# A change to a kernel

A Trainium2 kernel in Tile for eight cores. Each change is traced through the code before it is run; then its result is given, and at the end why.

## The inputs

From the reference program:

~~~python
D_MODEL = 2048
BATCH = 1
SEQ = 256
DEPTH = 1
DEEPNORM_ALPHA = (2.0 * DEPTH) ** 0.25
DEEPNORM_BETA = (8.0 * DEPTH) ** -0.25
LN_EPS = 1e-5
RMS_EPS = 1e-6
ROPE_THETA = 10000.0
NEG_INF = -1e30
Q_BLOCK = 128
D_FF = 5632
FFN_RES_WEIGHT = 0.5
MLA_HEADS = 8
MLA_Q_RANK = 512
MLA_KV_RANK = 256
MLA_NOPE_DIM = 128
MLA_ROPE_DIM = 64
MLA_V_DIM = 128
NSA_HEADS = 8
NSA_KV_HEADS = 2
NSA_HEAD_DIM = 128
NSA_GROUP = NSA_HEADS // NSA_KV_HEADS
CMP_BLOCK = 32
CMP_STRIDE = 16
CMP_HIDDEN = 256
SEL_BLOCK = 64
SEL_TOPK = 16
WINDOW = 512
N_BRANCH = 3
FORCE_BONUS = 1e4
MIX_WIDTH = MLA_HEADS * MLA_V_DIM + NSA_HEADS * NSA_HEAD_DIM
NSA_KV_WIDTH = NSA_KV_HEADS * NSA_HEAD_DIM
IN_SIZES = (MLA_Q_RANK, MLA_KV_RANK, MLA_ROPE_DIM, NSA_HEADS * NSA_HEAD_DIM,
            NSA_KV_WIDTH, NSA_KV_WIDTH, NSA_KV_WIDTH, NSA_KV_WIDTH, NSA_KV_WIDTH, NSA_KV_WIDTH,
            N_BRANCH * NSA_HEADS)
IN_COLS = sum(IN_SIZES)
kernel_name = "hybrid_mla_nsa_macaron_deepnorm"
~~~

The reference program's inputs, by name, type and shape, before any split over the cores:

~~~text
x: bfloat16 [1, 256, 2048]
ffn1_w_gate: bfloat16 [1, 2048, 5632]
ffn1_w_up: bfloat16 [1, 2048, 5632]
ffn1_w_down: bfloat16 [1, 5632, 2048]
ln1_g: bfloat16 [1, 2048]
ln1_b: bfloat16 [1, 2048]
w_in: bfloat16 [1, 2048, 3416]
mla_q_norm_g: bfloat16 [1, 512]
mla_w_uq: bfloat16 [1, 512, 1536]
mla_kv_norm_g: bfloat16 [1, 256]
mla_w_ukv: bfloat16 [1, 256, 2048]
nsa_gate_b: bfloat16 [1, 24]
nsa_cmp_pe_k: bfloat16 [1, 32, 128]
nsa_cmp_w1_k: bfloat16 [1, 4096, 256]
nsa_cmp_w2_k: bfloat16 [1, 256, 128]
nsa_cmp_pe_v: bfloat16 [1, 32, 128]
nsa_cmp_w1_v: bfloat16 [1, 4096, 256]
nsa_cmp_w2_v: bfloat16 [1, 256, 128]
w_out: bfloat16 [1, 2048, 2048]
ln2_g: bfloat16 [1, 2048]
ln2_b: bfloat16 [1, 2048]
ffn2_w_gate: bfloat16 [1, 2048, 5632]
ffn2_w_up: bfloat16 [1, 2048, 5632]
ffn2_w_down: bfloat16 [1, 5632, 2048]
ln3_g: bfloat16 [1, 2048]
ln3_b: bfloat16 [1, 2048]
~~~

## The kernel

This version passes the check below. Parts that the changes do not touch are left out, as marked.

~~~python
import contextlib
import ml_dtypes
import numpy as np
from concourse import mybir, bass
import concourse.tile as tile
AX = ("core_a", "core_b", "hbm")
BF = mybir.dt.bfloat16
F32 = mybir.dt.float32
AF = mybir.ActivationFunctionType
OP = mybir.AluOpType
AXX = mybir.AxisListType.X
ALL = [list(range(8))]
ALPHA = 2.0 ** 0.25
NEG = -1e30
def input_shard_spec():
    col = (None, None, AX)
    return {
        "ffn1_w_gate": col, "ffn1_w_up": col, "ffn1_w_down": (None, AX, None),
        "ffn2_w_gate": col, "ffn2_w_up": col, "ffn2_w_down": col,
        "mla_w_uq": col, "mla_w_ukv": col, "w_out": col,
        "ln3_g": (None, AX), "ln3_b": (None, AX),
    }
# ... lines 23 to 25 left out
    def cs(d):
        half = d // 2
        inv = np.float32(10000.0) ** (-np.arange(half, dtype=np.float32) * np.float32(2.0 / d))
        ang = inv[:, None] * pos[None, :]
        c, sn = np.cos(ang), np.sin(ang)
        return np.concatenate([c, c], 0), np.concatenate([sn, -sn], 0)
# ... lines 32 to 53 left out
def kernel(tc, ins, outs):
    nc = tc.nc
    pe, act, dve, pool, sp = nc.tensor, nc.scalar, nc.vector, nc.gpsimd, nc.sync
    SYNC = mybir.DependencyInfo(mybir.DependencyClass.Sync, mybir.DependencyReason.DATA)
# ... lines 58 to 61 left out
    def load(dst, src, after=None, eng=None):
        d = (eng or sp).dma_start(out=dst, in_=src)
        if after is not None:
            tc.add_manual_dep(d.ins, after.ins.name, SYNC, reason="pace the load")
        return d
    with tc.sbuf_pool(name="sb", bufs=1) as sb, tc.psum_pool(name="ps", bufs=1) as pp, \
            tc.sbuf_pool(name="wk", bufs=1) as wk:
        def T(shape, dt=BF, name=None, tag=None, bufs=1):
            return sb.tile(shape, dt, name=name, tag=tag or name, bufs=bufs)
        def W(shape, dt=BF, name=None, tag=None, bufs=2):
            return wk.tile(shape, dt, name=name, tag=tag or name, bufs=bufs)
        def PS(shape=(128, 512), dt=F32, tag="acc", bufs=6):
            return pp.tile(list(shape), dt, name=tag, tag=tag, bufs=bufs)
        def PM(shape=(128, 512), dt=F32):
            return PS(shape, dt, "mis", 2)
        xT = T([128, 16, 256], name="xT", tag="xT8")
        hgA = T([128, 8, 768], name="hgA")
        hgB = T([128, 8, 640], name="hgB")
        zg = T([128, 8, 2, 256], name="zg")
        sg1 = T([128, 9, 4], F32, name="sg1")
        sg2 = T([128, 9, 4], F32, name="sg2")
# ... lines 83 to 87 left out
        cG = T([128, 8, 60], name="cG")
        yG = hgB[:].rearrange("p r f -> p (r f)")[:, 0:4096].rearrange("p (j r f) -> p j r f", j=2, r=8)
        oG = yG
        og = zg
        xv = ins["x"][0]
        def gu_views(pre):
            return (ins[pre + "_w_gate"][0].rearrange("(k p) f -> p k f", p=128),
                    ins[pre + "_w_up"][0].rearrange("(k p) f -> p k f", p=128))
        def alloc_ffn(n):
            return dict(
                wA=T([128, 16, 2, 384], name="wA" + n, tag="wA"),
                wB=T([128, 16, 2, 320], name="wB" + n, tag="wB"),
                dD=T([128, 5, 2048], name="dD" + n, tag="dD"),
                dC=T([128, 8, 256], name="dC" + n, tag="dC"),
                wC=T([128, 16, 2, 64], name="wC" + n, tag="wC"))
# ... lines 103 to 106 left out
        def load_x(a, b, after=None):
            d = sp.dma_start(out=xT[:, a:b, :], in_=xv[:, 128 * a:128 * b], transpose=True)
            if after is not None:
                tc.add_manual_dep(d.ins, after.ins.name, SYNC, reason="pace the load")
        def load_B(f, gv, uv, k0, k1, after=None, eng=None):
            load(f["wB"][:, k0:k1, 0, :], gv[:, k0:k1, 384:704], after, eng)
            return load(f["wB"][:, k0:k1, 1, :], uv[:, k0:k1, 384:704], after, eng)
        def load_A(f, gv, uv, k0, k1, after=None, eng=None):
            load(f["wA"][:, k0:k1, 0, :], gv[:, k0:k1, 0:384], after, eng)
            return load(f["wA"][:, k0:k1, 1, :], uv[:, k0:k1, 0:384], after, eng)
        for a, b in ((0, 2), (2, 4)):
            load_x(a, b)
        load_A(f1, g1v, u1v, 0, 1, eng=act)
        load_A(f1, g1v, u1v, 1, 2, eng=act)
        for k in range(2, 8, 2):
            load_A(f1, g1v, u1v, k, k + 2, eng=act)
            load_B(f1, g1v, u1v, k - 2, k, eng=act)
        load_B(f1, g1v, u1v, 6, 8, eng=act)
        load_A(f1, g1v, u1v, 8, 10, eng=act)
        misc = T([128, 316], name="misc")
        rope = T([128, 4, 256], name="rope")
        sel = T([128, 3], name="sel")
        vecs = T([128, 128], name="vecs")
        pes = T([64, 128], name="pes")
        pp_id = pool.partition_id()
        gateb = T([128, 3], name="gateb")
        ln3g = T([128, 256], name="ln3g")
        ln3b = T([128, 256], name="ln3b")
        ident = misc[:, 0:128]
        causal = misc[:, 128:256]
        cadd = misc[:, 256:286].rearrange("p (t k) -> p t k", t=2)
        cmul = misc[:, 286:316].rearrange("p (t k) -> p t k", t=2)
        cos128, sin128 = rope[:, 0, :], rope[:, 1, :]
        cos64, sin64 = rope[0:64, 2, :], rope[0:64, 3, :]
        ones = T([128, 128], name="ones")
        dve.memset(ones[:], 1.0)
        wz = T([128, 256], name="wz")
        dve.memset(wz[:], 0.0)
        ones_d = T([128, 1], name="ones_d")
        dve.memset(ones_d[:], 1.0 / 2048)
        mhalf = T([128, 4], F32, name="mhalf")
        dve.memset(mhalf[:], -0.5)
        for t_, e_ in ((sg1, 1e-5), (sg2, 1e-5)):
            dve.memset(t_[:, 8, :], 0.0)
            dve.memset(t_[:, 8, 1:4:2], e_)
        dve.memset(sg3[:, :, 8, :], 0.0)
        dve.memset(sg3[:, :, 8, 2:3], 2048 * 4e-5)
        kc = T([128, 264], name="kc")
        dve.memset(kc[:, 256:264], 0.0)
        pv = dve.partition_id()
        recv = [hgA, hgB, zg, sg1, sg2, sg3, rG, cG]
        NS = 32
        pA = T([128, 16, 128], name="pA", tag="w4")
        pP = T([128, 16, 256], name="pP", tag="w8")
        pQ = T([128, 16, 128], name="pQ")
        wv = ins["w_in"][0].rearrange("(k p) f -> p k f", p=128)
        sid = sp.partition_id()
        a_col = sp.snap(sid * 128 + ((sid + 1) // 8) * 2392)
        p_col = sp.snap(1856 + (sid % 6) * 256)
        q_col = sp.snap(832 + sid * 128)
        l0 = sp.snap((sid % 4) * 1024)
        f2 = None
        g2v, u2v = gu_views("ffn2")
        JORD = [2 * r + j for j in range(2) for r in range(8)]
        ALLT = slice(0, 256)
        NSC = 128.0 ** -0.5
        with contextlib.ExitStack() as stack:
            stack.enter_context(tc.manual_schedule())
            def gather(dst, src, pat="R p f -> S p R f"):
                s = sems.pop(0)
                n = cc.remote_dma_broadcast_einops(dst, src, remote_sem=s, repeat=pat)
                cc.wait_inc(s, n, acquire=[dst])
            def a2a(dst, src, pat="R p S f -> S p R f"):
                s = sems.pop(0)
                n = cc.remote_dma_broadcast_einops(dst, src, remote_sem=s, rearrange=pat)
                cc.wait_inc(s, n, acquire=[dst])
            def preload(func):
                d = W([128, 1], F32, name="pre")
                act.activation(d[:], mhalf[:, 0:1], func)
            def warm(n, wt=None, start=True):
                if wt is None:
                    wt = PM()[:, 0:256]
                for _ in range(n):
                    r = pe.matmul(wt, lhsT=ones[:], rhs=wz[:], start=start, stop=True, skip_group_check=True)
                return r
            def small_products(ps, col, w, gb, k):
                pe.matmul(ps[:, 2 * col:2 * col + 2], lhsT=w, rhs=gb[:, k, :], start=(col == 0 and k == 0), stop=(k == 15),
                          skip_group_check=True)
            def up_A(p1, wA, k, rhs, first, last):
                for i in range(3):
                    for s in range(2):
                        r = pe.matmul(p1[i][:, 256 * s:256 * s + 256], lhsT=wA[:, k, s, 128 * i:128 * i + 128],
                                  rhs=rhs, start=(first and s == 0), stop=(last and s == 1), skip_group_check=True)
                return r
            def up_B(p2, wB, k, rhs, first, last):
                for i in range(2):
                    for s in range(2):
                        pe.matmul(p2[i][:, 256 * s:256 * s + 256], lhsT=wB[:, k, s, 128 * i:128 * i + 128],
                                  rhs=rhs, start=(first and s == 0), stop=(last and s == 1), skip_group_check=True)
            def up_C(p, wC, k, rhs, first, last):
                pe.matmul(p[:, 0:256], lhsT=wC[:, k].rearrange("p s f -> p (s f)"), rhs=rhs, start=first, stop=last)
            def copy_C(f):
                for c in range(4):
                    act.copy(f["wC"][:, 4 * c:4 * c + 4], f["wB"][:, 4 * c:4 * c + 4, :, 256:320])
            def glu(dst, gp, up, w=128):
                sg = W([128, 256], name="sg")
                act.activation(sg[0:w], gp, AF.Silu)
                for d, s in dst:
                    r = dve.tensor_tensor(d, up[:, s], sg[0:w, s], OP.mult)
                return r
            hA = T([128, 3, 256], name="hA1", tag="hA")
            hB = T([128, 2, 256], name="hB1", tag="hB")
            h5 = T([128, 256], name="h5")
            p1 = [PS() for _ in range(3)]
            warm(11)
            p2 = [PS() for _ in range(3)]
            def copy_C1(k):
                dve.tensor_copy(f1["wC"][:, k:k + 2], f1["wB"][:, k:k + 2, :, 256:320])
            def up_C1(k):
                up_C(p2[2], f1["wC"], k, xT[:, k, :], k == 0, k == 15)
            def up_A1(k):
                return up_A(p1, f1["wA"], k, xT[:, k, :], k == 0, k == 15)
            def up_B1(k):
                copy_C1(k)
                for kk in (k, k + 1):
                    up_B(p2, f1["wB"], kk, xT[:, kk, :], kk == 0, kk == 15)
# ... lines 233 to 261 left out
            for i in range(3):
                hA1 = glu([(hA[:, i, :], ALLT)], p1[i][:, 0:256], p1[i][:, 256:512])
            load(misc[:], misc_d[:, :], up5, pool)
            for n, nm in enumerate(("ln1_g", "ln1_b", "ln2_g", "ln2_b")):
# ... lines 266 to 269 left out
            load(pes[32:64, :], ins["nsa_cmp_pe_v"][0], up5, pool)
            cc = stack.enter_context(tc.collective(replica_groups=ALL, shared_outs=[t[:] for t in recv], sems=NS))
            sems = list(cc.sems)
            for k in range(8, 16, 2):
                act.copy(f1["wC"][:, k:k + 2], f1["wB"][:, k:k + 2, :, 256:320])
            for k in range(8, 16):
                up_B(p2, f1["wB"], k, xT[:, k, :], False, k == 15)
            for i in range(2):
                hB1 = glu([(hB[:, i, :], ALLT)], p2[i][:, 0:256], p2[i][:, 256:512])
            for k in range(8, 16):
                up_C1(k)
            glu([(h5[64 * u:64 * u + 64], ALLT) for u in range(2)], p2[2][0:64, 0:256], p2[2][64:128, 0:256], 64)
            preload(AF.Exp)
            ident32 = T([128, 128], F32, name="ident32")
# ... lines 284 to 299 left out
            own = T([128, 4, 2], F32, name="own")
            dve.tensor_copy(own[:], vq[:, :, bass.ds(2 * pv, 2)])
            gA = T([128, 1], F32, name="gA")
            gcol = dve.snap(pv + 64)
            dve.tensor_copy(gA[:], vT[:, bass.ds(gcol, 1)])
            aown = T([128, 4, 2], F32, name="aown")
            dve.tensor_scalar(aown[:], own[:], ALPHA, None, OP.mult)
            bown = T([128, 4, 2], F32, name="bown")
            dve.tensor_scalar(bown[:], own[:], 2 * ALPHA, None, OP.mult)
            xa1 = T([128, 2, 256], F32, name="xa1", tag="xa")
            dve.tensor_scalar(xa1[:], xT[:, bass.ds(2 * pv, 2), :], ALPHA, None, OP.mult)
            def pre_gain(xa, n, eng=dve):
                xg = T([128, 2, 256], F32, name="xg%d" % n, tag="xg")
                for j in range(2):
                    eng.tensor_scalar(xg[:, j, :], xa[:, j, :], own[:, 2 * n, j:j + 1], None, OP.mult)
                return xg
            xg1 = pre_gain(xa1, 0)
            hg1 = T([128, 2], F32, name="hg1")
            dve.tensor_scalar(hg1[:], own[:, 0, :], 0.5, None, OP.mult)
            load(pP[:], wv[:, :, bass.ds(p_col, 256)])
            wuq = T([128, 4, 192], name="wuq")
            wukv = T([128, 2, 256], name="wukv")
            w2 = T([128, 2, 2, 128], name="w2")
            def load_Q(a, b, after=None):
                return load(pQ[:, 4 * a:4 * b, :], wv[:, 4 * a:4 * b, bass.ds(q_col, 128)], after)
            load(sel[:], sel_d[:, :].rearrange("p (c b) -> p c b", b=3)[:, bass.ds(sid, 1), :])
            load(gateb[:], ins["nsa_gate_b"][0].rearrange("(b h) -> b h", h=8)[:, bass.ds(sid, 1)]
                 .rearrange("b h -> (b h)").partition_broadcast(128))
            load(wukv[:], ins["mla_w_ukv"][0].rearrange("(k p) f -> p k f", p=128))
            load_Q(0, 1)
            ys = T([128, 2, 8, 256], name="ys", tag="x8")
            def down1(bk, S, j, i, **flags):
                w = f1["dD"][:, i, 256 * S + 128 * j:256 * S + 128 * j + 128]
                pe.matmul(bk[S // 2][:, 256 * (S % 2):256 * (S % 2) + 256], lhsT=w, rhs=hA[:, i, :] if i < 3 else hB[:, i - 3, :],
                          skip_group_check=True, **flags)
            def down1_half(bk, j, first):
                for g in range(2):
                    for v in range(2):
                        for u in range(2):
                            pe.matmul(bk[2 * g + u][:, 256 * v:256 * v + 256],
                                      lhsT=f1["dC"][64 * u:64 * u + 64, 2 * g + v, 128 * j:128 * j + 128],
                                      rhs=h5[64 * u:64 * u + 64, :], start=(first and v == 0), stop=False, skip_group_check=True)
            def put(bk, S, j, ts=slice(0, 256)):
                if S % 2:
                    pv_ = bk[S // 2][:].rearrange("p (s f) -> p s f", s=2)
                    f = act.copy if S % 4 == 3 else dve.tensor_copy
                    return f(ys[:, j, S - 1:S + 1, ts], pv_[:, :, ts])
            def total(j, y, ts=slice(0, 256)):
                for r in range(8):
                    pe.matmul(y[:, ts], lhsT=ident, rhs=yG[:, j, r, ts], start=(r == 0 and ts.start == 0), stop=(r == 7),
                              skip_group_check=True)
            zq_i = []
            def send_z(y, j, ts, coef, xa, xg, cg, z, zs, zq=None):
                zi = dve.scalar_tensor_tensor(zs[:, j, ts], y[:, ts], cg[:, j:j + 1], xg[:, j, ts], OP.mult, OP.add)
                gather(zg[:, :, j, ts], zs[:, j, ts])
                dve.scalar_tensor_tensor(z[:, j, ts], y[:, ts], coef, xa[:, j, ts], OP.mult, OP.add)
                if zq is None:
                    zq = W([128, 2, 256], name="zq", tag="f1k", bufs=6)
                act.activation(zq[:, 1, ts], z[:, j, ts], AF.Square)
                zq_i.append(act.copy(zq[:, 0, ts], z[:, j, ts]))
                return zi, zq
            def add_stats(j, zq, stp):
                for s in (1, 0):
                    for t in range(2):
                        r = pe.matmul(stp[:, 2 * t + s:2 * t + s + 1], lhsT=zq[:, s, 128 * t:128 * t + 128], rhs=ones_d[:],
                                  start=(j == 0 and s == 1 and t == 0), stop=(j == 1), skip_group_check=True)
                return r
            TH = (slice(0, 128), slice(128, 256))
            bk = [PS() for _ in range(4)]
            for S in range(8):
                for i in range(3):
                    down1(bk, S, 0, i, start=(S % 2 == 0 and i == 0), stop=False)
            down1_half(bk, 0, False)
            for S in range(8):
                for i in range(3, 5):
                    down1(bk, S, 0, i, start=False, stop=(i == 4 and S % 2 == 1))
                pi = put(bk, S, 0)
            a2a(yG[:, 0], ys[:, 0])
            for c in range(0, 16, 8):
                load(pA[:, c:c + 8, :], wv[:, c:c + 8, bass.ds(a_col, 128)], pi)
            bk = [PS() for _ in range(4)]
            down1_half(bk, 1, True)
            z1 = T([128, 2, 256], F32, name="z1", tag="z")
            zs1 = T([128, 2, 256], name="zs1", tag="zs")
            y0 = PS()
            for ts in TH:
                for S in range(8):
                    for i in range(5):
                        w = f1["dD"][:, i, 256 * S + 128:256 * S + 256]
                        pe.matmul(bk[S // 2][:, 256 * (S % 2) + ts.start:256 * (S % 2) + ts.stop], lhsT=w,
                                  rhs=hA[:, i, ts] if i < 3 else hB[:, i - 3, ts], start=False, stop=(i == 4 and S % 2 == 1),
                                  skip_group_check=True)
                    pi = put(bk, S, 1, ts)
                a2a(yG[:, 1, :, ts], ys[:, 1, :, ts])
                if ts.start == 0:
                    total(0, y0)
                    zi, zq0 = send_z(y0, 0, ALLT, 0.5, xa1, xg1, hg1, z1, zs1)
            def send_stats(stp, sg_):
                st = W([128, 4], F32, name="st")
                sti = dve.tensor_copy(st[:], stp[:, 0:4])
                gather(sg_[:, 0:8], st[:])
                return sti
            def stats(sg_):
                tot = W([128, 2, 2], F32, name="tot")
                dve.tensor_reduce(tot[:].rearrange("p a b -> p (a b)"), sg_.rearrange("p r f -> p f r"), AXX, OP.add)
                var = W([128, 2], F32, name="var")
                for t in range(2):
                    dve.scalar_tensor_tensor(var[:, t:t + 1], tot[:, t, 0:1], tot[:, t, 0:1], tot[:, t, 1:2], OP.mult, OP.subtract)
                dve.tensor_scalar(var[:], var[:], -1.0, 1e-5, OP.mult, OP.max)
                rstd = W([128, 2], F32, name="rstd")
                pool.tensor_tensor(rstd[:], var[:], mhalf[:, 0:2], OP.pow)
                return tot, var, rstd
            def spread(cols, dst):
                bp = PM()
                for t in range(2):
                    pe.matmul(bp[:, 128 * t:128 * t + 128], lhsT=cols[t].to_broadcast([128, 128]), rhs=ident32[:],
                              start=(t == 0), stop=(t == 1), skip_group_check=True)
                if dst is not None:
                    act.copy(dst[:], bp[:, 0:256])
                return bp[:, 0:256]
            def token_rows(sg_, n):
                tot, var, rstd = stats(sg_[:])
                rm = W([128, 2, 2], F32, name="rm")
                dve.tensor_copy(rm[:, 0], rstd[:])
                dve.tensor_tensor(rm[:, 1], tot[:, :, 0], rstd[:], OP.mult)
                hl = W([128, 2, 4], name="hl")
                rmf = rm[:].rearrange("p c t -> p (c t)")
                dve.tensor_copy(hl[:, 0], rmf)
                dve.tensor_tensor(hl[:, 1], rmf, hl[:, 0], OP.subtract)
                rb = T([128, 256], F32, name="rb%d" % n, tag="rb")
                mrb = T([128, 256], F32, name="mrb%d" % n, tag="mrb")
                bp = PM()
                for c in range(2):
                    for t in range(2):
                        for h in range(2):
                            pe.matmul(bp[:, 256 * c + 128 * t:256 * c + 128 * t + 128],
                                      lhsT=hl[:, h, 2 * c + t:2 * c + t + 1].to_broadcast([128, 128]), rhs=ident,
                                      start=(c == t == h == 0), stop=(h == 1), skip_group_check=True)
                act.copy(rb[:], bp[:, 0:256])
                act.copy(mrb[:], bp[:, 256:512])
                return rb, mrb
            def own_x(z, rb, mrb, g, b, out, eng=dve, js=(0, 1)):
                for j in js:
                    t = W([128, 256], F32, name="tg", tag="f1k", bufs=6)
                    eng.tensor_tensor(t[:], z[:, j, :], rb[:], OP.mult)
                    eng.tensor_tensor(t[:], t[:], mrb[:], OP.subtract)
                    eng.tensor_scalar(out[:, j, :], t[:], g[:, j:j + 1], b[:, j:j + 1], OP.mult, OP.add)
            wps = PM()
            tiles = [pP[:, :, 0:128], pP[:, :, 128:256], pA[:], pQ[:]]
            def smalls(cs, a=0, b=16):
                for c in cs:
                    for k in range(a, b):
                        small_products(wps, c, tiles[c][:, k, :], gb[0], k)
            def shift_rows(wpv, n):
                nwx = W([128, 3, 6], name="nwx")[:, 0:n]
                dve.tensor_scalar(nwx[:, :, 0:2], wpv[:, :, 0:1].to_broadcast([128, n, 2]), -1.0, None, OP.mult)
                dve.tensor_copy(nwx[:, :, 3:5], wpv[:, :, 1:2].to_broadcast([128, n, 2]))
                dve.scalar_tensor_tensor(nwx[:, :, 2], wpv[:, :, 0], -1.0, nwx[:, :, 0], OP.mult, OP.subtract)
                dve.tensor_tensor(nwx[:, :, 5], wpv[:, :, 1], nwx[:, :, 3], OP.subtract)
                pt = PS([128, n, 128], BF)
                for c in range(n):
                    pe.transpose(pt[0:6, c, :], nwx[:, c, :], ident)
                nwT = W([6, 3, 128], name="nwT")[:, 0:n]
                act.copy(nwT, pt[0:6])
                return nwT
            pb = PS()
            pa = PS()
            pq = PS()
            outp = [pb[:, 0:256], pb[:, 256:512], pa[:, 0:256], pq[:, 0:256]]
            def proj(cs, j, a=0, b=8):
                for k in JORD[8 * j + a:8 * j + b]:
                    for c in cs:
                        pe.matmul(outp[c], lhsT=tiles[c][:, k, :], rhs=zg[:, k // 2, k % 2, :], start=(k == 0 and c != 1),
                                  stop=False, skip_group_check=True)
            def proj_k(c, ks_):
                for k in ks_:
                    pe.matmul(outp[c], lhsT=tiles[c][:, k, :], rhs=zg[:, k // 2, k % 2, :], start=(k == 0), stop=False,
                              skip_group_check=True)
            smalls((0, 1))
            y1 = PS()
            total(1, y1, TH[0])
            zi, zq1 = send_z(y1, 1, TH[0], 0.5, xa1, xg1, hg1, z1, zs1)
            for c in range(0, 4, 2):
                r = 128 - 32 * c
                load(rope[0:r, c:c + 2], rope_d[0:r, :].rearrange("p (a f) -> p a f", a=4)[:, c:c + 2], zi)
            proj((0, 1), 0, 0, 3)
            total(1, y1, TH[1])
            zi, _ = send_z(y1, 1, TH[1], 0.5, xa1, xg1, hg1, z1, zs1, zq1)
            proj((0, 1), 0, 3, 7)
            stp = PM()
            add_stats(0, zq0, stp)
            add_stats(1, zq1, stp)
            sti = send_stats(stp, sg1)
            proj((0, 1), 0, 7, 8)
            smalls((2,))
            w1 = T([128, 2, 8, 256], name="w1", tag="xT8")
            for i, nm in ((1, "nsa_cmp_w1_v"), (0, "nsa_cmp_w1_k")):
                load(w1[:, i], ins[nm][0][bass.ds(l0, 1024), :].rearrange("(l p) f -> p l f", p=128), zq_i[-1])
            load_Q(1, 4, zq_i[-1])
            proj((0, 1), 1, 0, 3)
            nw012 = shift_rows(wps[:, 0:6].rearrange("p (c b) -> p c b", b=2), 3)
            proj((0, 1), 1, 3, 7)
            tot, var, rstd = stats(sg1[:])
            tk = W([128, 2, 6], name="tk", bufs=1)
            dve.tensor_copy(tk[:, :, 0:3:2], tot[:, :, 0:1].to_broadcast([128, 2, 2]))
            dve.tensor_tensor(tk[:, :, 1:2], tot[:, :, 0:1], tk[:, :, 0:1], OP.subtract)
            rb = T([128, 256], F32, name="rb1", tag="rb")
            std = W([128, 2, 1], F32, name="std", bufs=1)
            dve.tensor_tensor(std[:, :, 0], var[:], rstd[:], OP.mult)
            dve.tensor_copy(tk[:, :, 3:6:2], std[:].to_broadcast([128, 2, 2]))
            dve.tensor_tensor(tk[:, :, 4:5], std[:], tk[:, :, 3:4], OP.subtract)
            spread([rstd[:, t:t + 1] for t in range(2)], rb)
            ptk = PS([128, 2, 128], BF)
            for t in range(2):
                pe.transpose(ptk[0:6, t, :], tk[:, t, :], ident)
            tkT = W([6, 256], name="tkT", bufs=1)
            dve.tensor_copy(tkT[:], ptk[0:6].rearrange("p t f -> p (t f)"))
            def shift(c):
                pe.matmul(outp[c], lhsT=(nw012[:, c] if c < 3 else nw3_[:, 0]), rhs=tkT[:], start=False, stop=True, skip_group_check=True)
            proj((0, 1), 1, 7, 8)
            shift(0)
            shift(1)
            proj((2,), 0)
            proj((2,), 1)
            shift(2)
            kvS = T([128, 2, 4, 256], name="kvS")
            for i in range(2):
                dve.tensor_tensor(kvS[:, i, 0, :], outp[i], rb[:], OP.mult)
                if i == 0:
                    act.copy(kvS[:, i, 1:4, :], kvS[:, i, 0, :].unsqueeze(1).to_broadcast([128, 3, 256]))
                else:
                    kvi = dve.tensor_copy(kvS[:, i, 1:4, :], kvS[:, i, 0, :].unsqueeze(1).to_broadcast([128, 3, 256]))
            a2a(kvG, kvS[:].rearrange("p a b f -> p (a b) f"))
            mr = W([128, 2], F32, name="mrs")
            dve.tensor_tensor(mr[:], tot[:, :, 0], rstd[:], OP.mult)
            mrb = T([128, 256], F32, name="mrb1", tag="mrb")
            aS = T([128, 2, 256], name="aS")
            ca = W([128, 256], F32, name="ca", tag="f1k", bufs=6)
            dve.tensor_tensor(ca[:], outp[2], rb[:], OP.mult)
            hi = act.activation(aS[:, 0, :], ca[:], AF.Identity, scale=gA[:])
            gather(aG[:, 0], aS[:, 0, :])
            sqA = W([128, 256], name="sqA")
            act.activation(sqA[:], ca[:], AF.Square)
            lo = dve.scalar_tensor_tensor(aS[:, 1, :], ca[:], gA[:], aS[:, 0, :], OP.mult, OP.subtract)
            smalls((3,), 0, 8)
            proj_k(3, range(0, 8))
            rp = PM()
# ... lines 547 to 550 left out
            rSi = dve.tensor_copy(rS[:], rp[:, 0:2])
            gather(rG[:], rS[:])
            load(wuq[:], ins["mla_w_uq"][0].rearrange("(k p) f -> p k f", p=128), kvi)
            gather(aG[:, 1], aS[:, 1, :])
            smalls((3,), 8, 16)
            proj_k(3, range(8, 16))
            nw3_ = shift_rows(wps[:, 6:8].rearrange("p (c b) -> p c b", b=2), 1)
            qs = T([128, 256], name="qs")
            def rope_steps(dst, src, co, si, d, eng):
                h = d // 2
                n = "p" if eng is pool else "d"
                t1 = W([128, 256], name="rt1" + n)[0:d]
                t2 = W([128, 256], name="rt2" + n)[0:d]
                yield eng.tensor_tensor(t1, src, co, OP.mult)
                yield eng.tensor_tensor(t2[0:h, :], src[h:d], si[h:d], OP.mult)
                yield eng.tensor_tensor(t2[h:d, :], src[0:h], si[0:h], OP.mult)
                yield eng.tensor_tensor(dst, t1, t2, OP.add)
            def rope_T(dst, src, co, si, d, eng=dve):
                return list(rope_steps(dst, src, co, si, d, eng))[-1]
# ... lines 570 to 572 left out
            f2 = alloc_ffn("2")
            def load_A2(c0, c1, after, halves=(0, 1)):
                for c in range(c0, c1):
                    kk = slice(JORD[2 * c], JORD[2 * c + 1] + 1, 2)
                    for s in halves:
                        load(f2["wA"][:, kk, s, :], (g2v, u2v)[s][:, kk, 0:384], after)
            ka = T([128, 2, 8, 15], name="ka")
            lq = dve.snap((pv % 4) * 8)
            lq1 = dve.snap((pv % 4) * 8 + 256)
            kvf = kvG.rearrange("p r f -> p (r f)")
            def window(i, win):
                wv3 = win.rearrange("p (i s) -> p s i", s=16)[:, 0:8, :]
                return dve.tensor_tensor(ka[:, i], wv3, peT[:, i, bass.ds(lq, 8)].unsqueeze(2).to_broadcast([128, 8, 15]), OP.add)
            class Branch:
                def __init__(self, bank):
                    self.bank = bank
                def scores(self, pairs):
                    sc = self.bank
                    pe.matmul(sc[:, 0:128], lhsT=ident, rhs=causal, start=True, stop=False, skip_group_check=True)
                    pe.matmul(sc[:, 256:384], lhsT=ident, rhs=causal, start=False, stop=False, skip_group_check=True)
                    for n, (a, b) in enumerate(pairs):
                        lst = n == len(pairs) - 1
                        pe.matmul(sc[:, 0:128], lhsT=a[:, 0:128], rhs=b[:, 0:128], start=False, stop=False, skip_group_check=True)
                        pe.matmul(sc[:, 128:384], lhsT=a[:, 128:256], rhs=b, start=False, stop=lst, skip_group_check=True)
                    self.reg = [sc[:, 0:128], sc[:, 128:384]]
                def maxima(self, scale):
                    mx = W([128, 2], F32, name="mx", bufs=4)
                    for t in range(2):
                        dve.tensor_reduce(mx[:, t:t + 1], self.reg[t], AXX, OP.max, negate=True)
                    if scale is not None:
                        dve.tensor_tensor(mx[:], mx[:], scale[:], OP.mult)
                    self.p = W([128, 384], name="p", bufs=3)
                    self.sm = W([128, 2], F32, name="sm", bufs=4)
                    self.preg = [self.p[:, 0:128], self.p[:, 128:384]]
                    for t in range(2):
                        act.activation(self.preg[t], self.reg[t], AF.Exp, bias=mx[:, t:t + 1],
                                       scale=1.0 if scale is None else scale[:, t:t + 1], accum_out=self.sm[:, t:t + 1])
                def normal(self, gate, eng):
                    rc = W([128, 2], F32, name="rc", bufs=4)
                    dve.reciprocal(rc[:], self.sm[:])
                    for t in range(2):
                        if gate is None:
                            eng.tensor_scalar(self.preg[t], self.preg[t], rc[:, t:t + 1], None, OP.mult)
                        else:
                            eng.tensor_scalar(self.preg[t], self.preg[t], rc[:, t:t + 1], gate[:, t:t + 1], OP.mult, OP.mult)
                def turn(self, bank):
                    self.tp = bank([128, 3, 128], BF)
                    for n in range(3):
                        pe.transpose(self.tp[:, n, :], self.p[:, 128 * n:128 * n + 128], ident)
                def fetch(self, eng):
                    self.pT = W([128, 3, 128], name="pT", bufs=3)
                    (act.copy if eng is act else eng.tensor_copy)(self.pT[:], self.tp[:])
                def values(self, v, oT, ofirst, olast):
                    pT = self.pT
                    pe.matmul(oT[:, 0:256], lhsT=v[0], rhs=pT[:, 0:2, :], start=ofirst, stop=False, skip_group_check=True)
                    pe.matmul(oT[:, 128:256], lhsT=v[1], rhs=pT[:, 2, :], start=False, stop=olast, skip_group_check=True)
            vt = T([128, 2, 2, 128], name="vt")
            ks = T([128, 2, 256], name="ks")
            oS = T([128, 2, 256], name="oS")
            qn_p, on, om, sc_n, sc_w, sc_m = (PS() for _ in range(6))
            kn_p = om[:, 256:512]
            qv_p = qn_p
            Bs, Bw, Bm = Branch(sc_n), Branch(sc_w), Branch(sc_m)
            cps = PM()
            def hidden(i, first):
                for h in range(2):
                    for l in range(8):
                        pe.matmul(cps[:, 30 * i + 15 * h:30 * i + 15 * h + 15], lhsT=w1[:, i, l, 128 * h:128 * h + 128],
                                  rhs=ka[:, i, l, :], start=first, stop=(l == 7), skip_group_check=True)
                        first = False
            def mla_q(h):
                for k in range(4):
                    pe.matmul(qn_p[:, 0:256], lhsT=wuq[:, k, 0:128], rhs=aG[:, h, k, :], start=(h == 0 and k == 0), stop=(h == 1 and k == 3), skip_group_check=True)
            def mla_k(h):
                for k in range(2):
                    pe.matmul(kn_p, lhsT=wukv[:, k, 0:128], rhs=aG[:, h, 4 + k, :], start=(h == 0 and k == 0), stop=(h == 1 and k == 1),
                              skip_group_check=True)
            window(1, kvf[:, bass.ds(lq1, 240)])
            rope_T(ks[:, 1, :], kvG[:, 4, :], cos128, sin128, 128, pool)
            hidden(1, True)
            shift(3)
            warm(3, sc_n[:, 0:256])
            rope_T(kc[:, 0:256], kvG[:, 0, :], cos128, sin128, 128)
            window(0, kc[:, bass.ds(lq, 240)])
            hidden(0, False)
            cS = T([128, 60], name="cS")
            csi = act.copy(cS[:], cps[:, 0:60])
            vp = PM([128, 2, 2, 128], BF)
            for i, r in enumerate((3, 5)):
                for t in range(2):
                    pe.transpose(vp[:, i, t, :], kvG[:, r, 128 * t:128 * t + 128], ident)
            act.copy(vt[:], vp[:])
            dve.scalar_tensor_tensor(qs[:], outp[3], NSC, rb[:], OP.mult, OP.mult)
            rq = rope_steps(qT[:], qs[:], cos128, sin128, 128, dve)
            next(rq), next(rq)
            ms = W([128, 4], F32, name="ms")
            dve.tensor_reduce(ms[:, 0:2], rG[:, 4:6, :].rearrange("p r f -> p f r"), AXX, OP.add)
            dve.tensor_reduce(ms[:, 2:4], rG[:, 0:4, :].rearrange("p r f -> p f r"), AXX, OP.add)
            dve.tensor_scalar(ms[:, 0:2], ms[:, 0:2], 1.0 / 256, 1e-6, OP.mult, OP.add)
            dve.tensor_scalar(ms[:, 2:4], ms[:, 2:4], 1.0 / 512, 1e-6, OP.mult, OP.add)
            gather(cG[:], cS[:])
            for i, nm in enumerate(("nsa_cmp_w2_k", "nsa_cmp_w2_v")):
                load(w2[:, i], ins[nm][0].rearrange("(k p) f -> p k f", p=128), csi)
# ... lines 676 to 693 left out
            xa2 = T([128, 2, 256], F32, name="xa2", tag="xa")
            own_x(z1, rb, mrb, aown[:, 0, :], aown[:, 1, :], xa2, pool, (0,))
            Bw.scores([(qT[:], ks[:, 1, :])])
            for k in range(4):
                pe.matmul(om[0:64, 0:256], lhsT=wuq[:, k, 128:192], rhs=aG[:, 0, k, :], start=False, stop=(k == 3), skip_group_check=True)
            gl = W([128, 2, 3], F32, name="gl")
            dve.tensor_tensor(gl[:], gp[:, 0:6].rearrange("p (t b) -> p t b", t=2), gateb[:].unsqueeze(1).to_broadcast([128, 2, 3]), OP.add)
            gt = T([128, 2, 3], F32, name="gt")
            act.activation(gt[:], gl[:], AF.Tanh, scale=0.5)
            qr0 = T([64, 256], name="qr0")
            act.copy(qr0[:], om[0:64, 0:256])
            Bs.scores([(qT[:], ks[:, 0, :])])
            mla_q(0)
            mla_k(1)
            hk = dve.snap((pv // 4) * 4)
            hx = W([128, 60], F32, name="hx")
            dve.tensor_reduce(hx[:], cG[:, bass.ds(hk, 4), :].rearrange("p r f -> p f r"), AXX, OP.add)
            hu = W([128, 60], F32, name="hu")
            dve.tensor_tensor(hu[:], hx[:], hx[:], OP.mult)
            dve.tensor_scalar(gt[:], gt[:], 0.5, 0.5, OP.mult, OP.add)
            dve.tensor_scalar(hu[:], hu[:], 0.044715, 1.0, OP.mult, OP.add)
            dve.tensor_tensor(gt[:, :, 0], gt[:, :, 0], cmul[:, :, 0], OP.mult)
            dve.tensor_tensor(hu[:], hu[:], hx[:], OP.mult)
# ... lines 717 to 720 left out
            mla_q(1)
            dve.tensor_scalar(hu[:], hu[:], 0.5, 0.5, OP.mult, OP.add)
            hh = W([128, 60], name="hh")
            dve.tensor_tensor(hh[:], hu[:], hx[:], OP.mult)
# ... lines 725 to 731 left out
            vcc = T([15, 128], name="vcc")
            act.copy(kcc[:], c2[:, 0:15])
            qn = T([128, 256], F32, name="qn")
            act.copy(qn[:], qn_p[:, 0:256])
            act.copy(vcc[:], c2[0:15, 128:256])
            qr = T([64, 256], name="qr")
            rope_T(qr[:], qr0[:], cos64, sin64, 64)
# ... lines 739 to 749 left out
            for t in range(2):
                for k in range(2):
                    pe.matmul(qv_p[:, 256 + 128 * t:384 + 128 * t], lhsT=aG[:, 0, 4 + k, 128 * t:128 * t + 128], rhs=wukv[:, k, 128:256],
                              start=False, stop=(t == 1 and k == 1), skip_group_check=True)
            mx = W([128, 2], F32, name="mx", bufs=4)
            dve.tensor_reduce(mx[:], scv, AXX, OP.max, negate=True)
            pc = W([128, 2, 15], F32, name="pc")
            sm = W([128, 2], F32, name="sm", bufs=4)
            for t in range(2):
                act.activation(pc[:, t, :], scv[:, t, :], AF.Exp, bias=mx[:, t:t + 1], accum_out=sm[:, t:t + 1])
            Bw.normal(gt[:, :, 2], pool)
            Bm.maxima(qscale)
            rc = W([128, 2], F32, name="rc", bufs=4)
            dve.reciprocal(rc[:], sm[:])
            Bs.turn(PM)
            Bs.fetch(dve)
            pcb = W([128, 2, 15], name="pcb")
            for t in range(2):
                dve.tensor_scalar(pcb[:, t, :], pc[:, t, :], rc[:, t:t + 1], gt[:, t, 0:1], OP.mult, OP.mult)
            wp2 = PS()
            def smalls2(n0, n1):
                for k in JORD[n0:n1]:
                    for c in range(4):
                        small_products(wp2, c, f2["wA"][:, k, c % 2, 128 * (c // 2):128 * (c // 2) + 128], gb[1], k)
# ... lines 774 to 780 left out
            dve.tensor_copy(pcT[:], tp[0:15].rearrange("p t f -> p (t f)"))
            xt = W([128, 256], F32, name="tg", tag="f1k", bufs=6)
            pool.tensor_tensor(xt[:], z1[:, 1, :], rb[:], OP.mult)
            pool.tensor_tensor(xt[:], xt[:], mrb[:], OP.subtract)
            vm = T([128, 2, 128], name="vm")
# ... lines 786 to 789 left out
            pe.matmul(on[:, 0:256], lhsT=vcc[:], rhs=pcT[:], start=False, stop=True, skip_group_check=True)
            for ts, cp in zip(TH, (act.copy, act.copy)):
                cp(oS[:, 1, ts], on[:, ts])
                gather(oG[:, 1, :, ts], oS[:, 1, ts])
            pool.tensor_scalar(xa2[:, 1, :], xt[:], aown[:, 0, 1:2], aown[:, 1, 1:2], OP.mult, OP.add)
            Bm.normal(None, dve)
            warm(2, wp2[:, 256:512])
# ... lines 797 to 799 left out
            Bm.values([vm[:, 0, :], vm[:, 1, :]], om, True, True)
            act.copy(oS[:, 0, TH[1]], om[:, TH[1]])
            oi = dve.tensor_copy(oS[:, 0, TH[0]], om[:, TH[0]])
            for ts in TH:
                gather(oG[:, 0, :, ts], oS[:, 0, ts])
            xg2 = pre_gain(xa2, 1, pool)
            load_A2(4, 5, oi, (1,))
# ... lines 807 to 809 left out
            smalls2(3, 5)
            y2 = [[PS(), PS()], [PS()]]
            z2 = T([128, 2, 256], F32, name="z2", tag="z")
            zs2 = T([128, 2, 256], name="zs2", tag="zs")
            def outp2(j, h, ts):
                y = y2[j][0 if j else ts.start // 128]
                for r in range(8):
                    pe.matmul(y[:, ts], lhsT=wo[:, 8 * h + r, 128 * j:128 * j + 128], rhs=oG[:, h, r, ts],
                              start=(h == 1 and r == 0 and (j == 0 or ts.start == 0)), stop=(h == 0 and r == 7), skip_group_check=True)
            for ts in TH:
                outp2(0, 1, ts)
                outp2(1, 1, ts)
            zq = [None, None]
            for n, ts in enumerate(TH):
                outp2(0, 0, ts)
                z2t, zq[0] = send_z(y2[0][n], 0, ts, 1.0, xa2, xg2, own[:, 2, :], z2, zs2, zq[0])
            load_A2(6, 7, z2t, (0,))
            outp2(1, 0, ALLT)
            smalls2(5, 10)
            z2i, zq[1] = send_z(y2[1][0], 1, ALLT, 1.0, xa2, xg2, own[:, 2, :], z2, zs2)
            p1 = [PS() for _ in range(2)]
            def g1(ts, k, n):
                for i in range(2):
                    for s in range(2):
                        pe.matmul(p1[i][:, 256 * s + ts.start:256 * s + ts.stop], lhsT=f2["wA"][:, k, s, 128 * i:128 * i + 128],
                                  rhs=zg[:, k // 2, k % 2, ts], start=(ts.start == n == s == 0), stop=False, skip_group_check=True)
            for n, k in enumerate(JORD[0:7]):
                g1(TH[0], k, n)
            stp = PM()
            add_stats(0, zq[0], stp)
            stm = add_stats(1, zq[1], stp)
            sti2 = send_stats(stp, sg2)
            for n, k in enumerate(JORD[7:8]):
                g1(TH[0], k, 7 + n)
            load_A2(6, 7, z2i, (1,))
            load_A2(7, 8, stm)
            for c in range(4):
                load_B(f2, g2v, u2v, 4 * c, 4 * c + 4, sti2)
            for n, k in enumerate(JORD[0:8]):
                g1(TH[1], k, n)
            smalls2(8, 12)
            for i in range(2):
# ... lines 852 to 868 left out
            def fin_A():
                i, gu, sg = pend.pop(0)
                dve.scalar_tensor_tensor(hA[:, i, :], gu[:, 1, :], nw2[:, 2 * i + 1, 1:2], sg[:], OP.add, OP.mult)
                gather(hgA[:, :, 256 * i:256 * i + 256], hA[:, i, :])
# ... lines 873 to 900 left out
            def up_3(i, k):
                for s in range(2):
                    pe.matmul(p2[i][:, 256 * s:256 * s + 256], lhsT=up3[i][:, k, s, :], rhs=x2T[:, k, :],
                              start=(k == 0 and s == 0), stop=(k == 15 and s == 1), skip_group_check=True)
# ... lines 905 to 928 left out
            def downA(t, i, r0=0, r1=8):
                for r in range(r0, r1):
                    pe.matmul(yt[t][:, 0:256], lhsT=hgA[:, r, 256 * i + 128 * t:256 * i + 128 * t + 128],
                              rhs=dA[:, r, i, :], start=False, stop=False, skip_group_check=True)
            def downB(t, last=True):
                for r in range(8):
                    for i in range(2):
                        pe.matmul(yt[t][:, 0:256], lhsT=hgB[:, r, 256 * i + 128 * t:256 * i + 128 * t + 128],
                                  rhs=dA[:, r, 3 + i, :], start=False, stop=(last and r == 7 and i == 1), skip_group_check=True)
            oF = T([128, 2, 256], name="oF")
            ov = outs[0][0].rearrange("(t p) (r f) -> t p r f", p=128, f=256)
            def fin_a(t):
                st3 = W([128, 6], F32, name="st3")
                dve.bn_stats(st3[:], yt[t][:, 0:256])
                gather(sg3[:, t, 0:8], st3[:])
            def fin_b(t):
                mv = W([128, 2], F32, name="mv3")
                dve.bn_aggr(mv[:], sg3[:, t].rearrange("p r f -> p (r f)"))
                rstd = W([128, 1], F32, name="rstd3")
                pool.tensor_tensor(rstd[:], mv[:, 1:2], mhalf[:, 0:1], OP.pow)
                zc = W([128, 256], F32, name="zc", tag="f1k", bufs=6)
                dve.scalar_tensor_tensor(zc[:], yt[t][:, 0:256], mv[:, 0:1], ln3g[:], OP.subtract, OP.mult)
                return zc, rstd
            def fin_c(t, zc, rstd):
                return dve.scalar_tensor_tensor(oF[:, t, :], zc[:], rstd[:, 0:1], ln3b[:], OP.mult, OP.add)
            def fin_d(t, p0=0, p1=128):
                gather(og[p0:p1, :, t, :], oF[p0:p1, t, :])
            def fin_e(t, p0=0, p1=128, q=sp):
                return q.dma_start(out=ov[t][p0:p1], in_=og[p0:p1, :, t, :])
# ... lines 958 to 979 left out
            tc.add_manual_dep(fin_e(0, 96, 128, act).ins, oi1.ins.name, SYNC, reason="pace the store")
# ... lines 981 to 986 left out
~~~

## The check

Each version is built for the chip and then run in the instruction-level simulator with its race detector on. The run must end, and the outputs must be finite and agree with the reference within bounds. A version can fail by a data race, a semaphore race, a deadlock, NaN or inf, wrong values, a read of memory that it has not written, or a refusal by the build. The simulator fills memory that was never written with NaN and refuses most reads of bytes that still belong to an earlier tile. Tile gives a tile its slot at its first write; tiles of one tag take their slots in the order in which the code first writes them, while other ready work may be reordered; a deadlock over slots is found when the kernel is built. The race detector takes semaphore waits and drains, with what follows from them, as order. Queue order serves between TensorE's matmuls and transposes, except in the row-tile case below; on another engine it does not order a compute instruction's write after an earlier compute instruction's read, whatever the distance. It also counts as data races, when nothing orders them, two engines on one PSUM bank and 32-partition quadrant, reads included; two matmuls from different row tiles of one tiling mode into one bank and quadrant; and two Pool instructions in which different Q7 cores both read or both write the same 16 partitions, the cores being counted from each operand's start partition. A wait on an engine's compute instruction covers its earlier compute instructions. Most reads of SBUF or PSUM bytes last written under another tensor's name are refused, padding included.

## Change 1, to the kernel above

~~~diff
--- before.py
+++ after.py
@@ -155,7 +155,7 @@
         dve.memset(kc[:, 256:264], 0.0)
         pv = dve.partition_id()
         recv = [hgA, hgB, zg, sg1, sg2, sg3, rG, cG]
-        NS = 32
+        NS = 33
         pA = T([128, 16, 128], name="pA", tag="w4")
         pP = T([128, 16, 256], name="pP", tag="w8")
         pQ = T([128, 16, 128], name="pQ")
@@ -339,10 +339,10 @@
                             pe.matmul(bk[2 * g + u][:, 256 * v:256 * v + 256],
                                       lhsT=f1["dC"][64 * u:64 * u + 64, 2 * g + v, 128 * j:128 * j + 128],
                                       rhs=h5[64 * u:64 * u + 64, :], start=(first and v == 0), stop=False, skip_group_check=True)
-            def put(bk, S, j, ts=slice(0, 256)):
+            def put(bk, S, j, ts=slice(0, 256), f=None):
                 if S % 2:
                     pv_ = bk[S // 2][:].rearrange("p (s f) -> p s f", s=2)
-                    f = act.copy if S % 4 == 3 else dve.tensor_copy
+                    f = f or (act.copy if S % 4 == 3 else dve.tensor_copy)
                     return f(ys[:, j, S - 1:S + 1, ts], pv_[:, :, ts])
             def total(j, y, ts=slice(0, 256)):
                 for r in range(8):
@@ -375,13 +375,14 @@
                     down1(bk, S, 0, i, start=False, stop=(i == 4 and S % 2 == 1))
                 pi = put(bk, S, 0)
             a2a(yG[:, 0], ys[:, 0])
-            for c in range(0, 16, 8):
-                load(pA[:, c:c + 8, :], wv[:, c:c + 8, bass.ds(a_col, 128)], pi)
+            def load_pA(a, b, after):
+                load(pA[:, a:b, :], wv[:, a:b, bass.ds(a_col, 128)], after)
+            load_pA(0, 8, pi)
             bk = [PS() for _ in range(4)]
             down1_half(bk, 1, True)
             z1 = T([128, 2, 256], F32, name="z1", tag="z")
             zs1 = T([128, 2, 256], name="zs1", tag="zs")
-            y0 = PS()
+            y0 = W([128, 256], F32, name="y0", tag="f1k", bufs=6)
             for ts in TH:
                 for S in range(8):
                     for i in range(5):
@@ -389,11 +390,17 @@
                         pe.matmul(bk[S // 2][:, 256 * (S % 2) + ts.start:256 * (S % 2) + ts.stop], lhsT=w,
                                   rhs=hA[:, i, ts] if i < 3 else hB[:, i - 3, ts], start=False, stop=(i == 4 and S % 2 == 1),
                                   skip_group_check=True)
-                    pi = put(bk, S, 1, ts)
+                    pi = put(bk, S, 1, ts, act.copy)
                 a2a(yG[:, 1, :, ts], ys[:, 1, :, ts])
                 if ts.start == 0:
-                    total(0, y0)
-                    zi, zq0 = send_z(y0, 0, ALLT, 0.5, xa1, xg1, hg1, z1, zs1)
+                    for th in TH:
+                        dve.tensor_reduce(y0[:, th], yG[:, 0, :, th].rearrange("p r f -> p f r"), AXX, OP.add)
+                        dve.scalar_tensor_tensor(zs1[:, 0, th], y0[:, th], hg1[:, 0:1], xg1[:, 0, th], OP.mult, OP.add)
+                        gather(zg[:, :, 0, th], zs1[:, 0, th])
+                    dve.scalar_tensor_tensor(z1[:, 0, :], y0[:], 0.5, xa1[:, 0, :], OP.mult, OP.add)
+            zq0 = W([128, 2, 256], name="zq", tag="f1k", bufs=6)
+            act.activation(zq0[:, 1, :], z1[:, 0, :], AF.Square)
+            act.copy(zq0[:, 0, :], z1[:, 0, :])
             def send_stats(stp, sg_):
                 st = W([128, 4], F32, name="st")
                 sti = dve.tensor_copy(st[:], stp[:, 0:4])
@@ -482,6 +489,7 @@
             for c in range(0, 4, 2):
                 r = 128 - 32 * c
                 load(rope[0:r, c:c + 2], rope_d[0:r, :].rearrange("p (a f) -> p a f", a=4)[:, c:c + 2], zi)
+            load_pA(8, 12, zi)
             proj((0, 1), 0, 0, 3)
             total(1, y1, TH[1])
             zi, _ = send_z(y1, 1, TH[1], 0.5, xa1, xg1, hg1, z1, zs1, zq1)
@@ -493,6 +501,7 @@
             proj((0, 1), 0, 7, 8)
             smalls((2,))
             w1 = T([128, 2, 8, 256], name="w1", tag="xT8")
+            load_pA(12, 16, zq_i[-1])
             for i, nm in ((1, "nsa_cmp_w1_v"), (0, "nsa_cmp_w1_k")):
                 load(w1[:, i], ins[nm][0][bass.ds(l0, 1024), :].rearrange("(l p) f -> p l f", p=128), zq_i[-1])
             load_Q(1, 4, zq_i[-1])
~~~

### Trace

**Step 1. The diff, hunk by hunk.**
- `NS = 33`: one more semaphore requested from `tc.collective`.
- `put(..., f=None)`: the caller may choose the evacuating engine.
- The loop loading `pA` (tag `w4`, `[128, 16, 128]`) becomes `load_pA(a, b, after)`. Here only k 0..7 are loaded, after `pi`.
- `y0`: a PSUM `acc` tile becomes an SBUF F32 tile, tag `f1k`, 1 KiB per partition.
- The j=1 puts all go to `act.copy`.
- `total(0, y0)` and `send_z(y0, 0, ...)` become VectorE reductions, two half gathers of `zs1`, one write of `z1[:, 0]`, and later ScalarE writes of `zq0`.
- `load_pA(8, 12, zi)` after the rope loads.
- `load_pA(12, 16, zq_i[-1])` after `w1 = T(...)`.

**Step 2. The semaphore count.** Each `gather` or `a2a` runs `s = sems.pop(0)`. The old j=0 `send_z` made one gather with ALLT. The new loop runs `gather(zg[:, :, 0, th], zs1[:, 0, th])` for th = 0:128 and 128:256, so two. The net is +1, and 32 + 1 = 33. Each transfer keeps its own semaphore, so no wait can be filled by another transfer's increments.

**Step 3. `put` with `act.copy`.** For j=0, `f` is None and `f or (...)` gives the old choice. For j=1, S = 1, 3, 5, 7 each copy `pv_[:, :, ts]`, `[128, 2, 128]` F32 in PSUM, to bf16 `ys[:, 1, S-1:S+1, ts]`. ScalarE may read PSUM and write SBUF. Does a TH[1] matmul meet a TH[0] copy in one bank? Both touch `bk[S // 2]` within one tensor, and the language serializes same-bank pairs of two engines within a tensor. That closes it.

**Step 4. PSUM tag `acc`.** Six slots. With `y0` removed, the second `bk` takes four, then `y1`, `pb` and `pa` follow in first-write order. `total(1, y1, TH[0])` comes after the last put in the code. Demand only falls, so no new slot cycle arises from the removal.

**Step 5. `y0` in `f1k`.** Sizes: 256 × 4 = 1024 bytes; `zq` is 2 × 256 × 2 = 1024 bytes. The first writes now run `y0`, `zq0`, `zq1`, `ca`, and so on. The last reader of `y0` is the `z1[:, 0, :]` instruction, which precedes `zq0`'s first write. Can six slots fill up and block? `y0` is free before `zq1` is needed, and `zq0` and `zq1` are released by `add_stats`; none of these waits on a later `f1k` tile.

**Step 6. The reduction's operands.** `yG[:, 0, :, th].rearrange("p r f -> p f r")` is `[128, 128, 8]`; reducing the innermost axis gives `[128, 128]`, the shape of `y0[:, th]`. The output is F32, so there is no low-precision accumulation. The bytes of `yG[:, 0]` come from `a2a(yG[:, 0], ys[:, 0])`, whose `wait_inc` acquires that view. First trip: `y0[:, 0:128]`, then `zs1[:, 0, 0:128]`, then its gather. Second trip: columns 128:256. Then `z1[:, 0, :]` reads `y0[:]`, now fully written. Both tensor inputs of each `scalar_tensor_tensor` are in SBUF from partition 0, the same quadrant. The engine's same-queue read-after-write hazard, which the Trainium skill's VectorE page says the DRAIN does not cover, gets a semaphore from the language because it tracks RAW.

**Step 7. `zq0`, `zi` and `zq_i`.** The removed block also did `zq_i.append(...)` for j=0 and assigned `zi` and `zq0`. `zq0` is now written in both planes before `add_stats(0, zq0, stp)`. `zi` is reassigned by `send_z(y1, 1, TH[0], ...)` before its first use in the rope loads. `zq_i[-1]` is used after both j=1 calls appended, so it is the same instruction as before. `pi` after the j=1 loop has no printed user.

**Step 8. Second part of `pA`.** `load_pA(8, 12, zi)` writes `pA[:, 8:12]`. It stands before `proj((0, 1), 0, 0, 3)`, which uses `tiles[0]` and `tiles[1]`, that is `pP` only. The reader of `pA` comes later. Within this piece, the writer precedes the reader.

**Step 9. Third part of `pA`.** Who reads `pA[:, 12:16]` first? The readers go through `tiles = [pP..., pP..., pA[:], pQ[:]]`, so c = 2 is `pA`. The code order after the hunk is:

`proj((0, 1), 0, 7, 8)`
`smalls((2,))`
`w1 = T(...)`
`load_pA(12, 16, zq_i[-1])`

`smalls(cs, a=0, b=16)` with cs = (2,) runs k = 0..15 and calls `small_products(wps, 2, pA[:, k, :], gb[0], k)`, a matmul with `lhsT=w`.
- k = 0 reads `pA[:, 0, :]`, written by `load_pA(0, 8, pi)`.
- k = 8 reads `pA[:, 8, :]`, written by `load_pA(8, 12, zi)`.
- k = 12 reads `pA[:, 12, :]`, and k = 15 reads `pA[:, 15, :]`; the only printed write of these is the load two lines further down.

**Step 10. Could something still put that load before the matmuls?** Dependencies are taken in the order the instructions are traced. Read then write is a WAR: the load is held until the four matmuls have read. `tc.manual_schedule()` is active too. The dependence on `zq_i[-1]` only delays the load. Before the change both 8-wide pieces were loaded far above, so `smalls((2,))` had all 16; the split lost that. The earlier call is `smalls((0, 1))`, which does not touch `pA`, and `smalls((3,), ...)` reads `pQ`. So the fault stands at k = 12..15 on every core and every schedule.

**Step 11. What the read meets.** The bytes k 12..15 of the `w4` slot have not been written as `pA`. Whether an earlier `w4` tile existed is in lines left out. If none did, the bytes are the NaN filling; if one did, they belong to an earlier tile and the read is refused. Left alone, NaN would enter `wps` columns 4:6, then `nw012`, `outp[2]` and the `aS` gather.

**Step 12. Weighing.** The semaphore count, tags, shapes and engines close. One fault is certain: `smalls((2,))` reads `pA[:, 12:16]` ahead of its only load. The expected failure is a read of memory never written (or of an earlier tile's bytes). NaN downstream is the other face of the same cause.

Verdict before the run: it reads memory that it has not written, or goes out of bounds (chance of passing: 4 in 100).

### Result

The version read memory that it had not written, or went out of bounds.

~~~text
concourse.bass_interp.WorkerFailure: Worker process crashed during simulation: 1 (exit code 1), 2 (exit code 1), 3 (exit code 1), 4 (exit code 1), 5 (exit code 1), 7 (exit code 1), 8 (exit code 1)
Worker 1 raised RuntimeError: Attempt to read data for sbuf tensor pA_167 (id: 33) accessed memory that's uninitialized
(The other workers' errors are in this exception's `raised`, and on stderr.)
~~~

## Trying a fix

Step 9 found this fault. Worker 1's "pA_167 (id: 33)" is the tile `pA`, whose k 12 to 15 `smalls((2,))` reads before `load_pA(12, 16, zq_i[-1])`. A repair must put that load ahead of the reader, keeping its pacing.

~~~diff
--- before.py
+++ after.py
@@ -500,7 +500,7 @@
             sti = send_stats(stp, sg1)
             proj((0, 1), 0, 7, 8)
+            load_pA(12, 16, zq_i[-1])
             smalls((2,))
             w1 = T([128, 2, 8, 256], name="w1", tag="xT8")
-            load_pA(12, 16, zq_i[-1])
             for i, nm in ((1, "nsa_cmp_w1_v"), (0, "nsa_cmp_w1_k")):
                 load(w1[:, i], ins[nm][0][bass.ds(l0, 1024), :].rearrange("(l p) f -> p l f", p=128), zq_i[-1])
~~~

All sixteen k of `pA` now have a writer ahead of `smalls((2,))`, so its matmuls wait for the loads. The pacing copy `zq_i[-1]` depends only on earlier TensorE work, which `add_stats(1, zq1, stp)` already awaits, so no cycle arises. The count of 33 semaphores matches the extra gather. The remaining risk is a hidden fault in the `f1k` slot order or in lines left out, and it is small. Chance of passing: 90 in 100.

The patched version passed the check.

The run confirms that issuing the last load before `smalls((2,))` cures the fault; the patched version was not run on a chip. The cure lies in the place of the load in the code: another pacing instruction, with the load left behind `smalls((2,))`, would not mend it. The forecast's "depends only on earlier TensorE work" is false: `z1` also needs VectorE's `xa1`, and `y1` needs the peers' data.

## Why change 1 failed

The rule is Tile's dependency order: a load that the code issues after a read is ordered behind it and cannot supply it. It comes from how Tile tracks reads and writes in the order in which the code issues them, and the passing run bears it out. Before the change, `for c in range(0, 16, 8)` loaded all 16 blocks well before `smalls((2,))`.

A chip would be harmed (not run): the four matmuls would take whatever bytes SBUF held, and the sums in `wps[:, 4:6]` would be wrong.

The trace in hindsight. The verdict was right, and steps 9 and 10 decided it. The message calls the bytes uninitialized; the cause does not depend on step 11's doubt, which rests on left-out lines. Step 4 is incomplete: "then `y1`, `pb` and `pa` follow" leaves out `pt` of `shift_rows` and `ptk`, both `acc` tiles first written between `pb` and `pa`. Step 10's "on every core" fits the code, which has no core-dependent branch there, though the message lists seven workers, without 6. The counts 32 + 1 = 33, 1024 bytes and `wps` columns 4:6 hold. The trace named no second fault, and the run of the patched version showed none.

To carry over. When one load is split into parts that are issued later, list for each part the first reader and its loop bounds, defaults included; in Tile a load that the code issues after the read is ordered behind it, so it cannot supply that read.
